# A change to a kernel

A Trainium2 kernel in Tile. Each change is traced through the code before it is run; then its result is given, and at the end why.

## The inputs

From the reference program:

~~~python
D_MODEL = 1024
BATCH = 1
SEQ = 2048
DEPTH = 1
D_MIX = D_MODEL
CONV_CH = D_MIX // 2
CONV_GROUPS = 8
CONV_WIDTH = 31
SB_HEADS = 8
SB_HEAD_DIM = 64
SB_WIDTH = SB_HEADS * SB_HEAD_DIM
Q_BLOCK = 128
D_FF = int(math.ceil((8 * D_MODEL / 3) / 256) * 256)
IN_COLS = 2 * CONV_CH + 3 * SB_WIDTH
EPS = 1e-6
kernel_name = "hymba_conformer_stickbreaking_sandwich"
_drawn_inputs = setup_inputs
def setup_inputs(seed: int = 0) -> dict:
    key = jax.random.key(seed)
    ks = jax.random.split(key, 16)
    nrm = jax.random.normal
    def gain(k, shape):
        return 1.0 + 0.05 * nrm(k, shape, jnp.float32)
    return {
        "x": nrm(ks[0], (BATCH, SEQ, D_MODEL), jnp.float32),
        "g_pre_mix": gain(ks[1], (DEPTH, D_MODEL)),
        "w_in": nrm(ks[2], (DEPTH, D_MODEL, IN_COLS), jnp.float32) * D_MODEL ** -0.5,
        "conv_w": nrm(ks[3], (DEPTH, CONV_WIDTH, 1, CONV_CH), jnp.float32) * CONV_WIDTH ** -0.5,
        "conv_b": 0.02 * nrm(ks[4], (DEPTH, CONV_CH), jnp.float32),
        "conv_ln_g": gain(ks[5], (DEPTH, CONV_CH)),
        "conv_ln_b": 0.02 * nrm(ks[6], (DEPTH, CONV_CH), jnp.float32),
        "attn_norm_g": gain(ks[7], (DEPTH, SB_HEADS, SB_HEAD_DIM)),
        "w_out": nrm(ks[8], (DEPTH, D_MIX, D_MODEL), jnp.float32) * D_MIX ** -0.5,
        "g_post_mix": gain(ks[9], (DEPTH, D_MODEL)),
        "g_pre_ffn": gain(ks[10], (DEPTH, D_MODEL)),
        "w_gate": nrm(ks[11], (DEPTH, D_MODEL, D_FF), jnp.float32) * D_MODEL ** -0.5,
        "w_up": nrm(ks[12], (DEPTH, D_MODEL, D_FF), jnp.float32) * D_MODEL ** -0.5,
        "w_down": nrm(ks[13], (DEPTH, D_FF, D_MODEL), jnp.float32) * D_FF ** -0.5,
        "g_post_ffn": gain(ks[14], (DEPTH, D_MODEL)),
    }
def setup_inputs(seed=0):
    import zlib
    import numpy as np
    out = dict(_drawn_inputs(seed))
    spreads = {}
    factors = {'conv_b': 3.474, 'conv_ln_b': 6.38}
    for name, (base, spread) in spreads.items():
        noise = np.random.default_rng([zlib.crc32(name.encode()), seed]).standard_normal(out[name].shape)
        drawn = base * np.exp(spread * noise) if base else spread * noise
        out[name] = __import__('jax').numpy.asarray(drawn.astype(out[name].dtype))
    for name, factor in factors.items():
        out[name] = (out[name] * factor).astype(out[name].dtype)
    return out
~~~

## The kernel

This version passes the check below.

~~~python
from contextlib import ExitStack
import concourse.bass as bass
import concourse.tile as tile
from concourse import mybir
from concourse.masks import make_identity
from concourse._compat import with_exitstack
F32 = mybir.dt.float32
F32R = mybir.dt.float32r
BF16 = mybir.dt.bfloat16
AF = mybir.ActivationFunctionType
ALU = mybir.AluOpType
AX = mybir.AxisListType
PSUM = bass.MemoryType.PSUM
DRAM = bass.MemoryType.DRAM
P = 128
S = 2048
D = 1024
KT = D // P
CH = 512
CB = CH // P
NH = 8
DH = 64
FF = 2816
NF = FF // P
G = 512
NG = S // G
TT = G // P
CW = 31
PAD = CW - 1
EPS = 1e-6
NEG = -1e30
NOM = 6
NA = 6
PLAN = (
    ("prep", 0, 0, 0, ("scaled", 0, 0, 0)), ("gv", 0, 0, 50), ("qkv", 0, 0, 74, ("scaled", 1, 4, 2)),
    ("prep", 1, 4, 0), ("qkv", 1, 22, 40), ("gv", 1, 10, 20),
    ("mix", 0, 0, 0), ("out", 0, 17, 40, ("scaled", 2, 2, 1)),
    ("prep", 2, 6, 0), ("qkv", 2, 20, 84, ("residual", 0, 2, 2)), ("gv", 2, 14, 48),
    ("mix", 1, 0, 0), ("out", 1, 8, 42, ("scaled", 3, 2, 1)),
    ("prep", 3, 4, 0), ("qkv", 3, 6, 60, ("residual", 1, 2, 2)), ("gv", 3, 4, 34, ("hscaled", 0, 2, 1)),
    ("fprep", 0, 6, 0), ("ffn", 0, 110, 60),
    ("mix", 2, 0, 0), ("out", 2, 10, 0, ("hscaled", 1, 2, 1)),
    ("fprep", 1, 6, 0), ("ffn", 1, 150, 250, ("residual", 2, 5, 3)),
)
LATE = 1.0
class Side:
    def __init__(self, gen, scale=1.0):
        self.gen = gen
        self.scale = scale
        self.pos = 0.0
        self.wait = None
        self.over = False
    def step(self):
        if self.over or (self.wait is not None and not self.wait()):
            return False
        self.wait = None
        try:
            r = next(self.gen)
        except StopIteration:
            self.over = True
            return False
        if callable(r):
            self.wait = r
        else:
            self.pos += r * self.scale
        return True
    def reach(self, pos):
        while self.pos < pos and self.step():
            pass
def beside(main, total, sides):
    starts = [sd.pos for sd, _ in sides]
    now = 0.0
    for r in main:
        if callable(r):
            while not r():
                if not any([sd.step() for sd, _ in sides]):
                    raise RuntimeError("nothing can go on")
            continue
        now += r / total
        for (sd, end), p0 in zip(sides, starts):
            sd.reach(p0 + (end - p0) * min(now, 1.0))
        yield r
@with_exitstack
def layer_kernel(ctx: ExitStack, tc: tile.TileContext, x, g_pre_mix, w_in, conv_w, conv_b, ln_g, ln_b,
                 attn_g, w_out, g_post_mix, g_pre_ffn, w_gate, w_up, w_down, g_post_ffn, out):
    nc = tc.nc
    cp = ctx.enter_context(tc.tile_pool(name="consts", bufs=1))
    dp = ctx.enter_context(tc.tile_pool(name="scratch", bufs=1, space=DRAM))
    wp = ctx.enter_context(tc.tile_pool(name="weights", bufs=2))
    rp = ctx.enter_context(tc.tile_pool(name="rows", bufs=3))
    sp = ctx.enter_context(tc.tile_pool(name="small", bufs=2))
    mm = ctx.enter_context(tc.tile_pool(name="mm", bufs=3, space=PSUM))
    idr = cp.tile([P, P], F32R, name="idr")
    id32 = idr.bitcast(F32)
    nhalf = cp.tile([P, 8], F32, name="nhalf")
    nc.gpsimd.memset(nhalf, -0.5)
    rstd2 = cp.tile([P, S // P], F32, name="rstd2")
    gpm = cp.tile([P, KT], F32, name="gpm")
    nc.sync.dma_start(gpm, g_pre_mix)
    gpf = cp.tile([P, KT], F32, name="gpf")
    nc.sync.dma_start(gpf, g_pre_ffn)
    hd = [dp.tile([P, D], F32, name=f"hd{t}") for t in range(S // P)]
    def const(pool, name, src, shape):
        t = pool.tile(shape, F32, name=name)
        nc.sync.dma_start(t, src)
        return t
    def bank(name):
        return mm.tile([P, G], F32, tag="mm", name=name)
    def ev(name, dt=F32, n=G):
        return rp.tile([P, n], dt, tag="ev", name=name, bufs=4)
    def row(name):
        return rp.tile([P, D], F32, tag="row", name=name, bufs=4)
    def gain(src):
        t = rp.tile([P, D], F32, tag="gain", name="gain", bufs=1)
        nc.sync.dma_start(t, src.partition_broadcast(P))
        return t
    def rstd_of(dst, ss, n, tag="ms"):
        w = dst.shape[-1]
        m = sp.tile([P, 8], F32, tag=tag, name=tag, bufs=4)
        nc.gpsimd.tensor_scalar(m[:, 0:w], ss, 1.0 / n, EPS, ALU.mult, ALU.add)
        nc.gpsimd.tensor_tensor(dst, m[:, 0:w], nhalf[:, 0:w], ALU.pow)
    def rms_of(dst, src):
        ss = sp.tile([P, 1], F32, tag="ss", name="ss", bufs=4)
        nc.scalar.activation(ev("junk", BF16, D), src, AF.Square, accum_out=ss)
        rstd_of(dst, ss, D)
    def load_w(src):
        raw = wp.tile([P, D], F32, tag="raw", name="raw")
        nc.sync.dma_start(raw, src)
        H = wp.tile([P, D], F32R, tag="wH", name="wH", bufs=3)
        nc.scalar.activation(H, raw, AF.Copy)
        L = wp.tile([P, D], F32R, tag="wL", name="wL", bufs=3)
        nc.gpsimd.tensor_tensor(L, raw, H.bitcast(F32), ALU.subtract)
        return H, L
    class Weights:
        def __init__(self, srcs, ahead=2):
            self.srcs = list(srcs)
            self.tiles = []
            self.n = 0
            self.ahead = ahead
        def next(self):
            while len(self.tiles) < min(self.n + 1 + self.ahead, len(self.srcs)):
                self.tiles.append(load_w(self.srcs[len(self.tiles)]))
            self.n += 1
            return self.tiles[self.n - 1]
    def split(ps, H, L):
        nc.scalar.activation(H, ps, AF.Copy)
        nc.vector.tensor_tensor(L, ps, H.bitcast(F32), ALU.subtract)
    def dense(pss, WH, WL, aH, aL):
        for k in range(KT):
            kc = slice(k * P, (k + 1) * P)
            for t, ps in enumerate(pss):
                nc.tensor.matmul(ps, WL[:, kc], aH[t](k), start=k == 0, stop=False)
            for t, ps in enumerate(pss):
                nc.tensor.matmul(ps, WH[:, kc], aH[t](k), start=False, stop=False)
            for t, ps in enumerate(pss):
                nc.tensor.matmul(ps, WH[:, kc], aL[t](k), start=False, stop=k == KT - 1)
    def to_col(rows, k, Hs, Ls, g):
        ps = bank("tps")
        for t in range(TT):
            nc.tensor.transpose(ps[:, t * P:(t + 1) * P], rows[t][:, k * P:(k + 1) * P], id32)
        H = Hs[k // 4][:, k % 4, :]
        nc.scalar.activation(H, ps, AF.Copy, scale=g[:, k:k + 1])
        nc.vector.scalar_tensor_tensor(Ls[k // 4][:, k % 4, :], ps, g[:, k:k + 1], H.bitcast(F32), ALU.mult,
                                       ALU.subtract)
    A = ExitStack()
    M = ExitStack()
    cm = M.enter_context(tc.tile_pool(name="mixed", bufs=1, side="right"))
    cc = ctx.enter_context(tc.tile_pool(name="mixconsts", bufs=1))
    xp = ctx.enter_context(tc.tile_pool(name="acts", bufs=1))
    C = ExitStack()
    fup = C.enter_context(tc.tile_pool(name="hidden", bufs=1))
    vp = C.enter_context(tc.tile_pool(name="conv", bufs=1))
    ap = A.enter_context(tc.tile_pool(name="attn", bufs=2))
    pp = A.enter_context(tc.tile_pool(name="psum", bufs=2, space=PSUM))
    cw = const(cc, "cw", conv_w, [P, CB, CW])
    cb_ = const(cc, "cbias", conv_b, [P, CB])
    lng = const(cc, "lng", ln_g.partition_broadcast(P), [P, CH])
    lnb = const(cc, "lnb", ln_b.partition_broadcast(P), [P, CH])
    ag = const(cc, "ag", attn_g, [P, CB])
    ident = ev("ident")[:, 0:P]
    make_identity(nc, ident)
    nc.vector.tensor_copy(idr, ident)
    msk = cc.tile([P, P], F32R, name="msk")
    m32 = ev("m32")[:, 0:P]
    nc.gpsimd.memset(m32, NEG)
    nc.gpsimd.affine_select(m32, m32, pattern=[[1, P]], compare_op=ALU.is_ge, fill=0.0, base=0,
                            channel_multiplier=-1)
    nc.vector.tensor_copy(msk, m32)
    fold = cc.tile([P, DH], F32, name="fold")
    nc.gpsimd.tensor_tensor(fold, id32[:, 0:DH], id32[:, DH:P], ALU.add)
    one = cc.tile([P, 1], F32, name="one")
    nc.gpsimd.memset(one, 1.0)
    gl = []
    for c in range(CB):
        t = vp.tile([P, PAD + G], F32, name=f"glu{c}")
        nc.gpsimd.memset(t[:, 0:PAD], 0.0)
        gl.append(t)
    qd = {}
    kd = {}
    vd = {}
    yd = {}
    for g in range(NG):
        for h in range(NH):
            qd[h, g] = dp.tile([2, DH, G], F32R, name=f"qd{h}_{g}")
            kd[h, g] = dp.tile([P, G], F32R, name=f"kd{h}_{g}")
        for p in range(CB):
            vd[p, g] = dp.tile([P, 2, G], F32R, name=f"vd{p}_{g}")
        for n in range(KT):
            yd[g] = dp.tile([P, TT, D], F32, name=f"yd{g}")
    done = set()
    def need(*what):
        return lambda: all(w in done for w in what)
    xs = {}
    rows = {}
    def scaled(T):
        r = row("xrow")
        nc.sync.dma_start(r, x[T * P:(T + 1) * P, :])
        rs = sp.tile([P, 1], F32, tag="rs", name="rs", bufs=4)
        rms_of(rs, r)
        nc.vector.tensor_scalar(r, r, rs, None, ALU.mult)
        rows[T] = r
    def hscaled(T):
        r = row("hrow")
        nc.sync.dma_start(r, hd[T])
        nc.vector.tensor_scalar(r, r, rstd2[:, T:T + 1], None, ALU.mult)
        rows["h", T] = r
    def cols(rs, tiles, g):
        for k in range(KT):
            to_col(rs, k, *tiles, g)
            yield 1
    def prep(g):
        xs[g] = xtiles()
        yield from cols([rows[g * TT + t] for t in range(TT)], xs[g], gpm)
    def xtiles():
        Hs, Ls = [], []
        for hf in range(2):
            H = xp.tile([P, 4, G], F32R, tag="xH", name="xH", bufs=2)
            L = xp.tile([P, 4, G], F32R, tag="xL", name="xL", bufs=2)
            Hs.append(H)
            Ls.append(L)
        return Hs, Ls
    base = {"val": 0, "gate": CB, "q": 2 * CB, "k": 3 * CB, "v": 4 * CB}
    def inproj(g, order):
        Hs, Ls = xs[g]
        aH = [lambda k: Hs[k // 4][:, k % 4, :]]
        aL = [lambda k: Ls[k // 4][:, k % 4, :]]
        wts = Weights([w_in[base[kind] + c] for kind, c in order])
        sg = None
        later = None
        for kind, c in order:
            ps = bank("inps")
            dense([ps], *wts.next(), aH, aL)
            if later is not None:
                later()
                later = None
            if kind == "gate":
                sg = ev("sg")
                nc.scalar.activation(sg, ps, AF.Sigmoid)
            elif kind == "val":
                if g > 0:
                    yield need(("taps", g - 1, c))
                    nc.gpsimd.tensor_copy(gl[c][:, 0:PAD], gl[c][:, G:G + PAD])
                nc.vector.tensor_tensor(gl[c][:, PAD:PAD + G], ps, sg, ALU.mult)
            elif kind == "v":
                vs = ev("vs")
                nc.scalar.activation(vs, ps, AF.Copy)
                def later(c=c, vs=vs):
                    pt = bank("vps").rearrange("p (t h d) -> p t h d", t=TT, h=2)
                    for t in range(TT):
                        nc.tensor.transpose(pt[:, t, :, :].rearrange("p h d -> p (h d)"), vs[:, t * P:(t + 1) * P],
                                            id32)
                    for h in range(2):
                        vt = ev("vt", F32R)
                        v4 = vt.rearrange("p (t l d) -> p t l d", t=TT, l=2)
                        split(pt[:, :, h, :], v4[:, :, 0, :], v4[:, :, 1, :])
                        nc.sync.dma_start(vd[c, g][:, h, :].bitcast(F32), vt.bitcast(F32))
                    done.add(("v", g, c))
            else:
                H = ev("qkH", F32R)
                L = ev("qkL", F32R)
                split(ps, H, L)
                for h in range(2):
                    hp = slice(h * DH, (h + 1) * DH)
                    if kind == "q":
                        dsts = (qd[2 * c + h, g][0], qd[2 * c + h, g][1])
                    else:
                        dsts = (kd[2 * c + h, g][0:DH, :], kd[2 * c + h, g][DH:P, :])
                    nc.sync.dma_start(dsts[0].bitcast(F32), H[hp, :].bitcast(F32))
                    nc.sync.dma_start(dsts[1].bitcast(F32), L[hp, :].bitcast(F32))
            if kind != "v":
                done.add((kind, g, c))
            yield 1
        if later is not None:
            later()
    conv = {}
    def taps(g):
        if g > 0:
            yield need(("mix", g - 1))
        acc = vp.tile([P, CB, G], F32, tag="acc", name="acc", bufs=1)
        conv[g] = acc
        for c in range(CB):
            yield need(("val", g, c))
            a = acc[:, c, :]
            tc.keep_in_program_order(
                nc.vector.tensor_scalar(a, gl[c][:, 0:G], cw[:, c, 0:1], cb_[:, c:c + 1], ALU.mult, ALU.add))
            yield 1
            for k in range(1, CW):
                tc.keep_in_program_order(
                    nc.vector.scalar_tensor_tensor(a, gl[c][:, k:k + G], cw[:, c, k:k + 1], a, ALU.mult, ALU.add))
                yield 1
            done.add(("taps", g, c))
        for _ in range(4):
            yield 3
        yield from convnorm(g)
    def convnorm(g):
        acc = conv[g]
        for t in range(TT):
            ts_ = slice(t * P, (t + 1) * P)
            ps = bank("lps")
            for c in range(CB):
                nc.tensor.transpose(ps[:, c * P:(c + 1) * P], acc[:, c, ts_], id32)
            y = vp.tile([P, CH], F32, tag="cy", name="cy", bufs=1)
            nc.scalar.activation(y, ps, AF.Copy)
            st = sp.tile([P, 6], F32, tag="st", name="st")
            nc.vector.bn_stats(st, y)
            mv = sp.tile([P, 3], F32, tag="mv", name="mv")
            nc.vector.bn_aggr(mv[:, 0:2], st)
            rstd_of(mv[:, 2:3], mv[:, 1:2], 1, "msc")
            nc.vector.scalar_tensor_tensor(y, y, mv[:, 0:1], lng, ALU.subtract, ALU.mult)
            nc.vector.scalar_tensor_tensor(y, y, mv[:, 2:3], lnb, ALU.mult, ALU.add)
            s = vp.tile([P, CH], F32, tag="cs", name="cs", bufs=1)
            nc.scalar.activation(s, y, AF.Sigmoid)
            nc.gpsimd.tensor_tensor(s, y, s, ALU.mult)
            for _ in range(4):
                yield 3
            pt = bank("cps").rearrange("p (c t) -> p c t", c=CB)
            for c in range(CB):
                nc.tensor.transpose(pt[:, c, :], s[:, c * P:(c + 1) * P], id32)
            nc.scalar.activation(acc[:, :, ts_], pt, AF.Copy)
        done.add(("conv", g))
    mc = {}
    def mix(g, tiles=None):
        yield need(("conv", g), ("attn", g))
        Hs, Ls = xtiles() if tiles is None else tiles()
        mc[g] = (Hs, Ls)
        for k in range(KT):
            m = conv[g][:, k, :] if k < CB else ma[g, k - CB]
            H = Hs[k // CB][:, k % CB, :]
            nc.scalar.activation(H, m, AF.Copy)
            nc.vector.tensor_tensor(Ls[k // CB][:, k % CB, :], m, H.bitcast(F32), ALU.subtract)
        done.add(("mix", g))
        yield 1
    ma = {}
    pinned = [False]
    def attn(g):
        heads = {}
        def begin(h):
            QH = ap.tile([P, G], F32R, tag="QH", name="QH")
            QL = ap.tile([P, G], F32R, tag="QL", name="QL")
            for i in range(2):
                hp = slice(i * DH, (i + 1) * DH)
                nc.sync.dma_start(QH[hp, :].bitcast(F32), qd[h, g][0].bitcast(F32))
                nc.sync.dma_start(QL[hp, :].bitcast(F32), qd[h, g][1].bitcast(F32))
            return dict(QH=QH, QL=QL, prev=[one] * TT, o=None)
        def fetch(h, c):
            K = ap.tile([P, G], F32R, tag="K", name="K")
            V = ap.tile([P, G], F32R, tag="V", name="V")
            nc.sync.dma_start(K.bitcast(F32), kd[h, c].bitcast(F32))
            nc.sync.dma_start(V.bitcast(F32), vd[h // 2, c][:, h % 2, :].bitcast(F32))
            return dict(h=h, c=c, K=K, V=V, A=[])
        def scores(u, j):
            hd_ = heads[u["h"]]
            diag = u["c"] == g
            w = (j + 1) * P if diag else G
            K = u["K"]
            z = pp.tile([P, G], F32, tag="z", name="z")
            js = slice(j * P, (j + 1) * P)
            mz = nc.tensor.matmul(z[:, 0:w], hd_["QL"][:, js], K[:, 0:w], start=True, stop=False)
            if pinned[0]:
                tc.keep_in_program_order(mz)
            nc.tensor.matmul(z[:, 0:w], hd_["QH"][:, js], K[:, 0:w], start=False, stop=not diag)
            if diag:
                nc.tensor.matmul(z[:, w - P:w], idr, msk, start=False, stop=True)
            om = ap.tile([P, G + 1], F32, tag="om", name="om", bufs=NOM)
            nc.gpsimd.tensor_copy(om[:, G:G + 1], hd_["prev"][j])
            nc.scalar.activation(om[:, G - w:G], z[:, 0:w], AF.Sigmoid, scale=-0.125)
            a = ap.tile([P, G], F32, tag="A", name="A", bufs=NA)
            nc.scalar.activation(a[:, 0:w], z[:, 0:w], AF.Sigmoid, scale=0.125)
            r = om[:, G - w:G + 1][:, ::-1]
            nc.vector.tensor_tensor_scan(r, r, r, one, ALU.mult, ALU.bypass)
            nc.gpsimd.tensor_tensor(a[:, 0:w], a[:, 0:w], om[:, G - w + 1:G + 1], ALU.mult)
            pv = sp.tile([P, 1], F32, tag="pv", name="pv", bufs=8)
            nc.gpsimd.tensor_copy(pv, om[:, G - w:G - w + 1])
            hd_["prev"][j] = pv
            u["A"].append(a)
            return w
        def values(u, b):
            hd_ = heads[u["h"]]
            diag = u["c"] == g
            if hd_["o"] is None:
                hd_["o"] = pp.tile([P, G], F32, tag="o", name="o", bufs=1)
            o = hd_["o"]
            q0 = b * P if diag else 0
            pt = pp.tile([P, G], F32, tag="at", name="at")
            for j in range(q0 // P, TT):
                nc.tensor.transpose(pt[:, j * P:(j + 1) * P], u["A"][j][:, b * P:(b + 1) * P], id32)
            TH = ap.tile([P, G], F32R, tag="TH", name="TH")
            TL = ap.tile([P, G], F32R, tag="TL", name="TL")
            split(pt[:, q0:G], TH[:, q0:G], TL[:, q0:G])
            vb = u["V"][:, b * P:(b + 1) * P]
            nc.tensor.matmul(o[:, q0:G], vb, TL[:, q0:G], start=diag and b == 0, stop=False)
            nc.tensor.matmul(o[:, q0:G], vb, TH[:, q0:G], start=False, stop=u["c"] == 0 and b == TT - 1)
            return G - q0
        pair = {}
        def fold_halves(h):
            p = h // 2
            if h % 2 == 0:
                ot = ap.tile([P, TT, 2, DH], F32, tag="ot", name="ot", bufs=1)
                pair[p] = ot
            ot = pair[p]
            oT = heads[h]["oT"]
            pf = pp.tile([P, TT, DH], F32, tag="at", name="pf")
            for j in range(TT):
                nc.tensor.matmul(pf[:, j, :], oT[:, j * P:(j + 1) * P], fold, start=True, stop=True)
            nc.scalar.activation(ot[:, :, h % 2, :], pf, AF.Copy)
            if h % 2 == 1:
                o3 = ot.rearrange("p t h d -> p (t h) d")
                sq = ap.tile([P, 2 * TT, DH], F32, tag="oT", name="sq", bufs=1)
                nc.scalar.activation(sq, o3, AF.Square)
                ss = sp.tile([P, 2, 8], F32, tag="ss8", name="ss8")
                nc.vector.tensor_reduce(ss[:, 0, :], sq, AX.X, ALU.add)
                rstd_of(ss[:, 1, :], ss[:, 0, :], DH, "msa")
                nc.vector.tensor_tensor(o3, o3, ss[:, 1, :].unsqueeze(2).to_broadcast([P, 2 * TT, DH]), ALU.mult)
        def back(h):
            p = h // 2
            ot = pair[p]
            pt = pp.tile([P, G], F32, tag="at", name="po")
            for j in range(TT):
                nc.tensor.transpose(pt[:, j * P:(j + 1) * P], ot[:, j, :, :].rearrange("p h d -> p (h d)"), id32)
            m = cm.tile([P, G], F32, tag=f"ma{p}", name="ma", bufs=2)
            nc.scalar.activation(m, pt, AF.Copy, scale=ag[:, p:p + 1])
            ma[g, p] = m
        units = [(h, c) for h in range(NH) for c in range(g, -1, -1)]
        last = None
        later = []
        for n in range(len(units) + 1):
            u = None
            if n < len(units):
                h, c = units[n]
                if c == g:
                    yield need(("q", g, h // 2), ("k", g, h // 2), ("v", g, h // 2))
                    heads[h] = begin(h)
                u = fetch(h, c)
            for i in range(TT):
                w = 0
                if u is not None:
                    w += scores(u, i)
                if last is not None:
                    w += values(last, i)
                later = [(k - 1, fn, a) for k, fn, a in later]
                while later and later[0][0] <= 0:
                    _, fn, a = later.pop(0)
                    if fn is back and g > 1:
                        yield need(("mix", g - 2))
                    fn(a)
                yield w
            if last is not None and last["c"] == 0:
                h = last["h"]
                oT = ap.tile([P, G], F32, tag="oT", name="oT", bufs=1)
                nc.scalar.activation(oT, heads[h]["o"], AF.Copy)
                heads[h]["oT"] = oT
                later.append((1, fold_halves, h))
                if h % 2:
                    later.append((4, back, h))
            last = u
        for _, fn, a in later:
            if fn is back and g > 1:
                yield need(("mix", g - 2))
            fn(a)
        done.add(("attn", g))
    def outproj(g):
        def half(i):
            return [lambda k: mc[g][i][k // CB][:, k % CB, :]]
        wts = Weights([w_out[n] for n in range(KT)])
        later = None
        for n in range(KT):
            ps = bank("ops")
            dense([ps], *wts.next(), half(0), half(1))
            if later is not None:
                later()
            yT = ev("yT")
            nc.scalar.activation(yT, ps, AF.Copy)
            def later(n=n, yT=yT):
                pt = bank("yps").rearrange("p (t d) -> p t d", t=TT)
                for t in range(TT):
                    nc.tensor.transpose(pt[:, t, :], yT[:, t * P:(t + 1) * P], id32)
                yb = ev("yb").rearrange("p (t d) -> p t d", t=TT)
                nc.scalar.activation(yb, pt, AF.Copy)
                nc.sync.dma_start(yd[g][:, :, n * P:(n + 1) * P], yb)
            yield 1
        later()
        done.add(("out", g))
    gpo = []
    def residual(T, rows_=None):
        g, t = divmod(T, TT)
        if t == 0:
            gpo.append(gain(g_post_mix))
        y = row("y") if rows_ is None else rows_("y")
        nc.sync.dma_start(y, yd[g][:, t, :])
        r = row("xr2") if rows_ is None else rows_("xr2")
        nc.sync.dma_start(r, x[T * P:(T + 1) * P, :])
        rs = sp.tile([P, 1], F32, tag="rs", name="rs", bufs=4)
        rms_of(rs, y)
        nc.vector.scalar_tensor_tensor(y, y, rs, gpo[-1], ALU.mult, ALU.mult)
        nc.gpsimd.tensor_tensor(y, y, r, ALU.add)
        nc.sync.dma_start(hd[T], y)
        rms_of(rstd2[:, T:T + 1], y)
        if rows_ is not None:
            nc.vector.tensor_scalar(r, y, rstd2[:, T:T + 1], None, ALU.mult)
            rows["h", T] = r
    def ffn(g0, NT, fx, acc, up, banks):
        HT = NT * TT
        aH = [lambda k, t=t: fx[t][0][k // 4][:, k % 4, :] for t in range(NT)]
        aL = [lambda k, t=t: fx[t][1][k // 4][:, k % 4, :] for t in range(NT)]
        srcs = []
        for f in range(NF):
            srcs += [w_gate[f]] + ([w_down[f - 1]] if f else []) + [w_up[f]]
        wts = Weights(srcs + [w_down[NF - 1]])
        def down(u, f):
            uH, uL = u
            WH, WL_ = wts.next()
            for tt in range(HT):
                us = slice(tt * P, (tt + 1) * P)
                for e in range(2):
                    es = slice(e * G, (e + 1) * G)
                    ps = bank("dps")
                    nc.tensor.matmul(ps, uL[:, us], WH[:, es], start=True, stop=False)
                    nc.tensor.matmul(ps, uH[:, us], WH[:, es], start=False, stop=False)
                    nc.tensor.matmul(ps, uH[:, us], WL_[:, es], start=False, stop=True)
                    if f == 0:
                        nc.vector.tensor_copy(acc[tt][:, es], ps)
                    else:
                        nc.vector.tensor_tensor(acc[tt][:, es], ps, acc[tt][:, es], ALU.add)
                if f == NF - 1:
                    tail(tt)
        gm = [None]
        def tail(tt):
            if gm[0] is None:
                gm[0] = gain(g_post_ffn)
            T = g0 * TT + tt
            rs = sp.tile([P, 1], F32, tag="rs", name="rs", bufs=4)
            o = acc[tt]
            rms_of(rs, o)
            r = row("hr2")
            nc.sync.dma_start(r, hd[T])
            nc.vector.scalar_tensor_tensor(o, o, rs, gm[0], ALU.mult, ALU.mult)
            nc.vector.tensor_tensor(r, r, o, ALU.add)
            nc.sync.dma_start(out[T * P:(T + 1) * P, :], r)
        u = None
        for f in range(NF):
            pg = [banks("pg") for _ in range(NT)]
            dense(pg, *wts.next(), aH, aL)
            ss = []
            for t in range(NT):
                s = ev("s")
                nc.scalar.activation(s, pg[t], AF.Sigmoid)
                nc.vector.tensor_tensor(s, s, pg[t], ALU.mult)
                ss.append(s)
            yield 1
            if u is not None:
                down(u, f - 1)
                yield 1
            pu = [banks("pu") for _ in range(NT)]
            dense(pu, *wts.next(), aH, aL)
            uH = up.tile([P, NT * G], F32R, tag="uH", name="uH")
            uL = up.tile([P, NT * G], F32R, tag="uL", name="uL")
            for t in range(NT):
                tc_ = slice(t * G, (t + 1) * G)
                nc.vector.tensor_tensor(ss[t], ss[t], pu[t], ALU.mult)
                nc.scalar.activation(uH[:, tc_], ss[t], AF.Copy)
                nc.vector.tensor_tensor(uL[:, tc_], ss[t], uH[:, tc_].bitcast(F32), ALU.subtract)
            u = (uH, uL)
            yield 1
        down(u, NF - 1)
        yield 1
    fx = {}
    def ffn_in(g):
        fx[g] = xtiles()
        yield from cols([rows["h", g * TT + t] for t in range(TT)], fx[g], gpf)
    gate_bank = [bank]
    def ffn_early(g):
        acc = []
        for i in range(2):
            a2 = cm.tile([P, 2, D], F32, tag="big", name="facc", bufs=2)
            acc += [a2[:, 0, :], a2[:, 1, :]]
        pinned[0] = True
        yield from ffn(g, 1, [fx[g]], acc, fup, lambda name: gate_bank[0](name))
        pinned[0] = False
    qkv = [(kind, c) for c in range(CB) for kind in ("q", "k", "v")]
    gv = [(kind, c) for c in range(CB) for kind in ("gate", "val")]
    def chain(gens):
        for gen in gens:
            yield from gen
    attn_s = Side(chain(attn(g) for g in range(NG)), 1.26e-3)
    taps_s = Side(chain(taps(g) for g in range(NG)))
    fns = {"prep": (prep, 8), "qkv": (lambda g: inproj(g, qkv), 12), "gv": (lambda g: inproj(g, gv), 8),
           "out": (outproj, 8), "mix": (mix, 1), "fprep": (ffn_in, 8), "ffn": (ffn_early, 69)}
    quick = {"scaled": scaled, "hscaled": hscaled, "residual": residual}
    a_pos = t_pos = 0.0
    last = None
    for name, g, da, dt, *mid in PLAN:
        fn, total = fns[name]
        a_pos += da
        t_pos += dt
        todo = []
        for what, q, first, every in mid:
            todo += [(first + every * t, quick[what], q * TT + t) for t in range(TT)]
        def due(n):
            while todo and n >= todo[0][0]:
                _, f_, q = todo.pop(0)
                f_(q)
        due(0)
        n = 0
        main = beside(fn(g), total, [(attn_s, a_pos), (taps_s, t_pos)])
        for r in main:
            n += r
            due(n)
            if attn_s.over and taps_s.over:
                last = main
                break
        due(1e9)
    assert last is not None
    A.close()
    with ExitStack() as E:
        ep = E.enter_context(tc.tile_pool(name="late", bufs=1, reuse_waits="tile"))
        fb = E.enter_context(tc.tile_pool(name="fpsum", bufs=5, space=PSUM, reuse_waits="tile"))
        gate_bank[0] = lambda name: fb.tile([P, G], F32, tag="gu", name=name)
        F = ExitStack()
        er = F.enter_context(tc.tile_pool(name="laterows", bufs=4, reuse_waits="tile"))
        def late():
            return tuple([ep.tile([P, 4, G], F32R, tag=f"late{n}{i}", name=f"late{n}{i}") for i in range(2)]
                         for n in "HL")
        f2 = []
        def finish_mixer():
            yield from mix(NG - 1, late)
            for r in outproj(NG - 1):
                yield r
            def erow(name):
                return er.tile([P, D], F32, tag=name, name=name, bufs=4 if name == "xr2" else 1)
            for t in range(TT):
                hscaled((NG - 2) * TT + t)
                residual((NG - 1) * TT + t, erow)
                yield 1
            f2.append(late())
            yield from cols([rows["h", (NG - 2) * TT + t] for t in range(TT)], f2[0], gpf)
        side = Side(finish_mixer())
        for r in last:
            side.reach(side.pos + r * LATE)
        while side.step():
            pass
        M.close()
        f3 = xtiles()
        for _ in cols([rows["h", (NG - 1) * TT + t] for t in range(TT)], f3, gpf):
            pass
        F.close()
        fo = ctx.enter_context(tc.tile_pool(name="ffnacc", bufs=1, side="right", reuse_waits="tile"))
        fu = E.enter_context(tc.tile_pool(name="ffnu", bufs=2, reuse_waits="tile"))
        acc = [fo.tile([P, D], F32, name=f"facc{t}") for t in range(2 * TT)]
        for _ in ffn(NG - 2, 2, [f2[0], f3], acc, fu, gate_bank[0]):
            pass
    C.close()
def _layout(inputs):
    import numpy as np
    a = {k: np.asarray(v) for k, v in inputs.items()}
    def cols(w):
        w = w.reshape(KT, P, -1, P)
        return np.ascontiguousarray(w.transpose(2, 1, 0, 3)).reshape(-1, P, D)
    def part(v):
        return np.ascontiguousarray(v.reshape(-1, P).T)
    return [
        ("x", a["x"].reshape(S, D)),
        ("g_pre_mix", part(a["g_pre_mix"])),
        ("w_in", cols(a["w_in"])),
        ("conv_w", np.ascontiguousarray(a["conv_w"].reshape(CW, CB, P).transpose(2, 1, 0))),
        ("conv_b", part(a["conv_b"])),
        ("conv_ln_g", a["conv_ln_g"].reshape(CH)),
        ("conv_ln_b", a["conv_ln_b"].reshape(CH)),
        ("attn_norm_g", part(a["attn_norm_g"])),
        ("w_out", cols(a["w_out"])),
        ("g_post_mix", a["g_post_mix"].reshape(D)),
        ("g_pre_ffn", part(a["g_pre_ffn"])),
        ("w_gate", cols(a["w_gate"])),
        ("w_up", cols(a["w_up"])),
        ("w_down", a["w_down"].reshape(NF, P, D)),
        ("g_post_ffn", a["g_post_ffn"].reshape(D)),
    ]
def kernel(**inputs):
    import numpy as _np
    import concourse.bacc as _bacc
    import concourse.tile as _tile
    from concourse import mybir as _mybir
    from concourse.bass_utils import run_bass_kernel_spmd as _run
    nc = _bacc.Bacc("TRN2", target_bir_lowering=False, num_devices=1)
    arrays, args = {}, []
    for name, a in _layout(inputs):
        a = _np.ascontiguousarray(a)
        arrays[f"in_{name}_dram"] = a
        args.append(nc.dram_tensor(f"in_{name}_dram", a.shape, _mybir.dt.from_np(a.dtype), kind="ExternalInput").ap())
    args.append(nc.dram_tensor("out_0_dram", (S, D), _mybir.dt.float32, kind="ExternalOutput").ap())
    with _tile.TileContext(nc, schedule_with_timeline_sim=True) as tc:
        layer_kernel(tc, *args)
    r = _run(nc, [arrays], core_ids=[0])
    return r.results[0]["out_0_dram"].reshape(1, S, D)
~~~

## The check

Each version is built for the chip and then run in the instruction-level simulator with its race detector on. The run must end, and the outputs must be finite and agree with the reference within bounds. A version can fail by a data race, a semaphore race, a deadlock, NaN or inf, wrong values, a read of memory that it has not written, or a refusal by the build. The simulator fills memory that was never written with NaN and refuses most reads of bytes that still belong to an earlier tile. Tile gives a tile its slot at its first write; tiles of one tag take their slots in the order in which the code first writes them, while other ready work may be reordered; a deadlock over slots is found when the kernel is built.

## Change 1, to the kernel above

~~~diff
--- before.py
+++ after.py
@@ -186,8 +186,6 @@
     nc.gpsimd.affine_select(m32, m32, pattern=[[1, P]], compare_op=ALU.is_ge, fill=0.0, base=0,
                             channel_multiplier=-1)
     nc.vector.tensor_copy(msk, m32)
-    fold = cc.tile([P, DH], F32, name="fold")
-    nc.gpsimd.tensor_tensor(fold, id32[:, 0:DH], id32[:, DH:P], ALU.add)
     one = cc.tile([P, 1], F32, name="one")
     nc.gpsimd.memset(one, 1.0)
     gl = []
@@ -198,15 +196,12 @@
     qd = {}
     kd = {}
     vd = {}
-    yd = {}
     for g in range(NG):
         for h in range(NH):
             qd[h, g] = dp.tile([2, DH, G], F32R, name=f"qd{h}_{g}")
             kd[h, g] = dp.tile([P, G], F32R, name=f"kd{h}_{g}")
         for p in range(CB):
             vd[p, g] = dp.tile([P, 2, G], F32R, name=f"vd{p}_{g}")
-        for n in range(KT):
-            yd[g] = dp.tile([P, TT, D], F32, name=f"yd{g}")
     done = set()
     def need(*what):
         return lambda: all(w in done for w in what)
@@ -419,10 +414,10 @@
                 pair[p] = ot
             ot = pair[p]
             oT = heads[h]["oT"]
-            pf = pp.tile([P, TT, DH], F32, tag="at", name="pf")
+            pf = pp.tile([P, TT, 2, DH], F32, tag="at", name="pf")
             for j in range(TT):
-                nc.tensor.matmul(pf[:, j, :], oT[:, j * P:(j + 1) * P], fold, start=True, stop=True)
-            nc.scalar.activation(ot[:, :, h % 2, :], pf, AF.Copy)
+                nc.tensor.transpose(pf[:, j, :, :].rearrange("p l d -> p (l d)"), oT[:, j * P:(j + 1) * P], id32)
+            nc.vector.tensor_reduce(ot[:, :, h % 2, :], pf.rearrange("p t l d -> p t d l"), AX.X, ALU.add)
             if h % 2 == 1:
                 o3 = ot.rearrange("p t h d -> p (t h) d")
                 sq = ap.tile([P, 2 * TT, DH], F32, tag="oT", name="sq", bufs=1)
@@ -478,36 +473,41 @@
                 yield need(("mix", g - 2))
             fn(a)
         done.add(("attn", g))
-    def outproj(g):
-        def half(i):
-            return [lambda k: mc[g][i][k // CB][:, k % CB, :]]
+    ys = {}
+    def outproj(g, rows_):
+        Hs, Ls = mc[g]
         wts = Weights([w_out[n] for n in range(KT)])
-        later = None
-        for n in range(KT):
-            ps = bank("ops")
-            dense([ps], *wts.next(), half(0), half(1))
-            if later is not None:
-                later()
-            yT = ev("yT")
-            nc.scalar.activation(yT, ps, AF.Copy)
-            def later(n=n, yT=yT):
-                pt = bank("yps").rearrange("p (t d) -> p t d", t=TT)
+        for e in range(2):
+            es = slice(e * G, (e + 1) * G)
+            for kp in range(CB):
+                WH, WL = wts.next()
                 for t in range(TT):
-                    nc.tensor.transpose(pt[:, t, :], yT[:, t * P:(t + 1) * P], id32)
-                yb = ev("yb").rearrange("p (t d) -> p t d", t=TT)
-                nc.scalar.activation(yb, pt, AF.Copy)
-                nc.sync.dma_start(yd[g][:, :, n * P:(n + 1) * P], yb)
-            yield 1
-        later()
+                    us = slice(t * P, (t + 1) * P)
+                    ps = bank("ops")
+                    for i in range(2):
+                        k = 2 * kp + i
+                        H, L = (h[k // CB][:, k % CB, us] for h in (Hs, Ls))
+                        wc = slice(i * G, (i + 1) * G)
+                        nc.tensor.matmul(ps, L, WH[:, wc], start=i == 0, stop=False)
+                        nc.tensor.matmul(ps, H, WH[:, wc], start=False, stop=False)
+                        nc.tensor.matmul(ps, H, WL[:, wc], start=False, stop=i == 1)
+                    if kp == 0:
+                        nc.scalar.activation(rows_[t][:, es], ps, AF.Copy)
+                    else:
+                        nc.vector.tensor_tensor(rows_[t][:, es], ps, rows_[t][:, es], ALU.add)
+                yield 1
+        ys[g] = rows_
         done.add(("out", g))
+    def big():
+        t = [cm.tile([P, 2, D], F32, tag="big", name="big", bufs=2) for _ in range(2)]
+        return [t[i // 2][:, i % 2, :] for i in range(TT)]
     gpo = []
-    def residual(T, rows_=None):
+    def residual(T, keep=False):
         g, t = divmod(T, TT)
         if t == 0:
             gpo.append(gain(g_post_mix))
-        y = row("y") if rows_ is None else rows_("y")
-        nc.sync.dma_start(y, yd[g][:, t, :])
-        r = row("xr2") if rows_ is None else rows_("xr2")
+        y = ys[g][t]
+        r = row("xr2")
         nc.sync.dma_start(r, x[T * P:(T + 1) * P, :])
         rs = sp.tile([P, 1], F32, tag="rs", name="rs", bufs=4)
         rms_of(rs, y)
@@ -515,9 +515,9 @@
         nc.gpsimd.tensor_tensor(y, y, r, ALU.add)
         nc.sync.dma_start(hd[T], y)
         rms_of(rstd2[:, T:T + 1], y)
-        if rows_ is not None:
-            nc.vector.tensor_scalar(r, y, rstd2[:, T:T + 1], None, ALU.mult)
-            rows["h", T] = r
+        if keep:
+            nc.vector.tensor_scalar(y, y, rstd2[:, T:T + 1], None, ALU.mult)
+            rows["h", T] = y
     def ffn(g0, NT, fx, acc, up, banks):
         HT = NT * TT
         aH = [lambda k, t=t: fx[t][0][k // 4][:, k % 4, :] for t in range(NT)]
@@ -551,10 +551,10 @@
             rs = sp.tile([P, 1], F32, tag="rs", name="rs", bufs=4)
             o = acc[tt]
             rms_of(rs, o)
+            nc.gpsimd.tensor_tensor(o, o, gm[0], ALU.mult)
             r = row("hr2")
             nc.sync.dma_start(r, hd[T])
-            nc.vector.scalar_tensor_tensor(o, o, rs, gm[0], ALU.mult, ALU.mult)
-            nc.vector.tensor_tensor(r, r, o, ALU.add)
+            nc.vector.scalar_tensor_tensor(r, o, rs, r, ALU.mult, ALU.add)
             nc.sync.dma_start(out[T * P:(T + 1) * P, :], r)
         u = None
         for f in range(NF):
@@ -589,10 +589,7 @@
         yield from cols([rows["h", g * TT + t] for t in range(TT)], fx[g], gpf)
     gate_bank = [bank]
     def ffn_early(g):
-        acc = []
-        for i in range(2):
-            a2 = cm.tile([P, 2, D], F32, tag="big", name="facc", bufs=2)
-            acc += [a2[:, 0, :], a2[:, 1, :]]
+        acc = big()
         pinned[0] = True
         yield from ffn(g, 1, [fx[g]], acc, fup, lambda name: gate_bank[0](name))
         pinned[0] = False
@@ -604,7 +601,7 @@
     attn_s = Side(chain(attn(g) for g in range(NG)), 1.26e-3)
     taps_s = Side(chain(taps(g) for g in range(NG)))
     fns = {"prep": (prep, 8), "qkv": (lambda g: inproj(g, qkv), 12), "gv": (lambda g: inproj(g, gv), 8),
-           "out": (outproj, 8), "mix": (mix, 1), "fprep": (ffn_in, 8), "ffn": (ffn_early, 69)}
+           "out": (lambda g: outproj(g, big()), 8), "mix": (mix, 1), "fprep": (ffn_in, 8), "ffn": (ffn_early, 69)}
     quick = {"scaled": scaled, "hscaled": hscaled, "residual": residual}
     a_pos = t_pos = 0.0
     last = None
@@ -636,20 +633,17 @@
         fb = E.enter_context(tc.tile_pool(name="fpsum", bufs=5, space=PSUM, reuse_waits="tile"))
         gate_bank[0] = lambda name: fb.tile([P, G], F32, tag="gu", name=name)
         F = ExitStack()
-        er = F.enter_context(tc.tile_pool(name="laterows", bufs=4, reuse_waits="tile"))
+        er = F.enter_context(tc.tile_pool(name="laterows", bufs=1, reuse_waits="tile"))
         def late():
             return tuple([ep.tile([P, 4, G], F32R, tag=f"late{n}{i}", name=f"late{n}{i}") for i in range(2)]
                          for n in "HL")
         f2 = []
         def finish_mixer():
             yield from mix(NG - 1, late)
-            for r in outproj(NG - 1):
-                yield r
-            def erow(name):
-                return er.tile([P, D], F32, tag=name, name=name, bufs=4 if name == "xr2" else 1)
+            yield from outproj(NG - 1, [er.tile([P, D], F32, name=f"y{t}") for t in range(TT)])
             for t in range(TT):
                 hscaled((NG - 2) * TT + t)
-                residual((NG - 1) * TT + t, erow)
+                residual((NG - 1) * TT + t, True)
                 yield 1
             f2.append(late())
             yield from cols([rows["h", (NG - 2) * TT + t] for t in range(TT)], f2[0], gpf)
@@ -675,6 +669,9 @@
     def cols(w):
         w = w.reshape(KT, P, -1, P)
         return np.ascontiguousarray(w.transpose(2, 1, 0, 3)).reshape(-1, P, D)
+    def halves(w):
+        w = w.reshape(CB, 2, P, 2, G)
+        return np.ascontiguousarray(w.transpose(3, 0, 2, 1, 4)).reshape(-1, P, D)
     def part(v):
         return np.ascontiguousarray(v.reshape(-1, P).T)
     return [
@@ -686,7 +683,7 @@
         ("conv_ln_g", a["conv_ln_g"].reshape(CH)),
         ("conv_ln_b", a["conv_ln_b"].reshape(CH)),
         ("attn_norm_g", part(a["attn_norm_g"])),
-        ("w_out", cols(a["w_out"])),
+        ("w_out", halves(a["w_out"])),
         ("g_post_mix", a["g_post_mix"].reshape(D)),
         ("g_pre_ffn", part(a["g_pre_ffn"])),
         ("w_gate", cols(a["w_gate"])),
~~~

### Trace

1. Hunks in order.
 - `fold` is removed; `fold_halves` now transposes into `pf` [P,TT,2,DH] (tag "at") and reduces on VectorE.
 - The DRAM tiles `yd` are removed.
 - `outproj(g, rows_)` accumulates into caller-supplied SBUF rows, stored as `ys[g]`. It uses bank tag "mm" and the "wH"/"wL" weights.
 - `big()` makes two `cm` tiles [P,2,D], tag "big", bufs=2.
 - `residual(T, keep)` takes `y = ys[g][t]`; `xr2` always comes from tag "row" (bufs=4).
 - The FFN `tail` reorders the gain multiply and the add.
 - `ffn_early` takes `acc = big()`, and PLAN's "out" takes `big()`.
 - Late rows: four `er` tiles `y0..y3`, bufs=1.
 - The host layout of `w_out` becomes `halves`.

2. `fold_halves`. `pf` is TT*2*DH = 512 fp32, exactly one bank. Each fp32 transpose of `oT[:, j*P:(j+1)*P]` writes 128 columns (l d). The view "p t l d -> p t d l" reduced over X sums l=0 and l=1, which is the removed product with `fold`. The output `ot[:, :, h % 2, :]` is [P,4,64], matching. VectorE may read PSUM and write fp32 to SBUF. Four transposes in one bank accumulate nothing across each other. This closes.

3. Layout. `halves` reshapes rows as (CB,2,P) and columns as (2,G), then orders (e,kp,p,i,col). Tile index e*4+kp holds the rows of k=2*kp+i in columns i*G. The code uses `k = 2 * kp + i`, `wc = slice(i * G, (i + 1) * G)` and iterates e outer, kp inner, so the indices match. In the matmul the lhsT is [K, 128 tokens] and the rhs [K, 512], giving [tokens, 512 columns]. `start=i == 0` is true only on the first of six matmuls and `stop=i == 1` on the last product. The kp==0 copy writes before the later kp add reads. Values close.

4. `tail`. `rms_of(rs, o)` reads o before the GPSIMD multiply by the gain. Then r = o*rs + r, the same formula. `gm[0]` is an SBUF row and GPSIMD touches no PSUM. This closes.

5. Tag "big" has two slots. Its users in code order are:
 - `out 0`, two tiles, read by `residual 0` within `qkv 2`;
 - `out 1`, two tiles, read by `residual 1` within `qkv 3`;
 - `ffn 0` acc, finished by its `tail`;
 - `out 2`, two tiles, read by `residual 2`;
 - `ffn 1` acc, two tiles.
 For the first four the readers of the previous pair are traced before the next pair's first write. For the last pair, PLAN reads `("ffn", 1, 150, 250, ("residual", 2, 5, 3))`, so T=8,9,10,11 are due at n=5,8,11,14. Does acc get its first write earlier?

6. Counting the yields of `ffn` by hand:
 - f=0: gate gives n=1; no down; up gives n=2.
 - f=1: gate gives n=3; `down(u, 0)` runs, then n=4; up gives n=5, and `residual(8)` is traced.
 - f=2: gate gives n=6, down gives n=7, up gives n=8, and `residual(9)` is traced.
 `down(u, 0)` executes `nc.vector.tensor_copy(acc[tt][:, es], ps)`, the first write of acc, before any `residual` of group 2. Both "big" slots still hold `ys[2]`. Slot 0 holds rows 0 and 1, so it needs residuals 8 and 9; slot 1 needs 10 and 11.

7. Can the scheduler run the residuals ahead of the blocked copy? Ready work may be reordered, so program position alone does not settle it. Blocked state: the acc[0] copy waits for slot 0. The dps tiles are in tag "mm" with bufs=3. `down(u, 0)` needs eight; three are filled and none can be evacuated.

 `residual(8)` needs a gain slot (freed by the `ffn 0` tail), a "row" slot, and "ev" for junk. In the "ev" order its junk follows `s` of f=1, whose pg bank was requested before the dps tiles. So `residual(8)` can run early.

8. `residual(9)` also needs an "ev" junk, through `nc.scalar.activation(ev("junk", BF16, D), src, AF.Square, accum_out=ss)` with src = y. In "ev" order, the `s = ev("s")` of f=2 (n=6) comes before it. That `s` is first written by the Sigmoid of `pg` for f=2. During PLAN `gate_bank[0]` is `bank`, so that pg is an "mm" tile behind the eight dps tiles of `down(u, 0)` and the pu of f=1.

 The cycle is: acc[0] copy → slot 0 release → junk of `residual(9)` → `s` of f=2 → pg of f=2 → dps banks → acc[0] copy. Every edge is a slot or a tag-order edge, and no reorder removes one.

9. Could the loop break earlier and pull all residuals in with `due(1e9)` before `s` of f=2? That needs both `attn_s.over` and `taps_s.over` at n≤5.
 - Attention 3 alone is 8*(2560+3*4096)*1.26e-3 ≈ 150 position units. The total is about 351.
 - PLAN's attention sum before this entry is 247 and rises by 150*n/69, so it ends near n≈48.
 - Taps total about 736 against 552 + 250*n/69, near n≈51.
 So the break comes far too late, and residuals 8 to 11 are traced at 5, 8, 11 and 14 as counted. In the passing code `residual` took y from `row("y")` filled by DMA from `yd`, so "big" carried only facc and the same PLAN offsets did not matter.

10. A second place, `finish_mixer`. `hscaled` holds rows 8..11 in tag "row" (bufs=4) until `cols` reads them. At t=3 all four slots hold hrow tiles, and then `r = row("xr2")` in `residual(15)` needs a fifth. It can only follow the release by `cols`, whose `tps` banks sit in the "mm" order behind dps tiles of later `last` steps. Those dps tiles depend on `s` tiles queued in "ev" behind the second junk of `residual(15)`. That junk waits on xr2. With `side` advancing one step per `last` step, this looks like another cycle, met later in the program.

11. Remaining: `y = ys[g][t]` in the late phase is written by `outproj` before `residual`. `keep` scales y after `hd[T]` is stored from it, with order tracked by Tile. The late pool shrinks from five 4 KiB rows to four, so space is no concern.

12. Weighing. Arithmetic, layout and operands close. The reuse of "big" by `out 2` and then the `ffn 1` accumulator, while `residual 2` stays scheduled at n=5,8,11,14, forms a slot cycle through tags "mm" and "ev". It holds on every schedule because tag order fixes it. The one in step 10 lies behind it. The forecast is a deadlock, which the build should find.

Verdict before the run: it deadlocks (chance of passing: 4 in 100).

### Result

The version deadlocked.

~~~text
DeadlockException: Deadlock detected!
Tile gain_19574 (needed by I-19575, InstDMACopy from kernel.py::115) is waiting for a slot of tag 'gain' (without tag= or offset=, a tile's tag is its name) of pool 'rows' (bufs=1); all of that tag's slots are held by gain_14806.
Tile dps_14631 (needed by I-14632, InstMatmult from kernel.py::537) is waiting for a slot of tag 'mm' of pool 'mm' (bufs=3); all of that tag's slots are held by dps_14616, dps_14621, dps_14626.
Tile wH_14721 (needed by I-14722, InstActivation from kernel.py::130) is waiting for a slot of tag 'wH' (without tag= or offset=, a tile's tag is its name) of pool 'weights' (bufs=3); all of that tag's slots are held by wH_14440, wH_14530, wH_14612.
Tile big_14338 (needed by I-14620, InstTensorCopy from kernel.py::541) is waiting for a slot of tag 'big' (without tag= or offset=, a tile's tag is its name) of pool 'mixed' (bufs=2); all of that tag's slots are held by big_13621, big_13622.
Tile K_15049 (needed by I-15051, InstDMACopy from kernel.py::363) is waiting for a slot of tag 'K' (without tag= or offset=, a tile's tag is its name) of pool 'attn' (bufs=2); all of that tag's slots are held by K_14662, K_14862.
Tile raw_14900 (needed by I-14901, InstDMACopy from kernel.py::128) is waiting for a slot of tag 'raw' (without tag= or offset=, a tile's tag is its name) of pool 'weights' (bufs=2); all of that tag's slots are held by raw_14719, raw_14827.
Tile QH_16252 (needed by I-16254, InstDMACopy from kernel.py::357) is waiting for a slot of tag 'QH' (without tag= or offset=, a tile's tag is its name) of pool 'attn' (bufs=2); all of that tag's slots are held by QH_14656, QH_15491.
Tile QL_16253 (needed by I-16255, InstDMACopy from kernel.py::358) is waiting for a slot of tag 'QL' (without tag= or offset=, a tile's tag is its name) of pool 'attn' (bufs=2); all of that tag's slots are held by QL_14657, QL_15492.
[cut]
~~~

## Trying a fix

Steps 6 and 8 found it: `big_14338`, first written by copy I-14620, waits on `big_13621` and `big_13622`, which `out 2` left for late residuals; `dps_14631` waits behind `dps_14616`, `dps_14621`, `dps_14626`. Group 2's residuals must precede `down(u, 0)`. Step 10's cycle needs `xr2` outside "row".

~~~diff
--- before.py
+++ after.py
@@ -41,5 +41,5 @@
     ("fprep", 0, 6, 0), ("ffn", 0, 110, 60),
     ("mix", 2, 0, 0), ("out", 2, 10, 0, ("hscaled", 1, 2, 1)),
-    ("fprep", 1, 6, 0), ("ffn", 1, 150, 250, ("residual", 2, 5, 3)),
+    ("fprep", 1, 6, 0), ("ffn", 1, 150, 250, ("residual", 2, 0, 1)),
 )
 LATE = 1.0
@@ -508,5 +508,5 @@
             gpo.append(gain(g_post_mix))
         y = ys[g][t]
-        r = row("xr2")
+        r = keep() if keep else row("xr2")
         nc.sync.dma_start(r, x[T * P:(T + 1) * P, :])
         rs = sp.tile([P, 1], F32, tag="rs", name="rs", bufs=4)
@@ -644,5 +644,5 @@
             for t in range(TT):
                 hscaled((NG - 2) * TT + t)
-                residual((NG - 1) * TT + t, True)
+                residual((NG - 1) * TT + t, lambda: er.tile([P, D], F32, name="xr2"))
                 yield 1
             f2.append(late())
~~~

Residuals 8 to 11 now fall due at n=0, 1, 2 and 3, and `down(u, 0)` is traced only after n=3, so both "big" slots can drain first. In the late phase `xr2` has its own slot while the four `hrow` tiles fill "row". The late pool holds four `y` tiles and one `xr2`, 20 KiB per partition, as in the passing kernel. A further hidden slot cycle remains the chief risk, but the other tag orders match the passing code. Chance of passing: 87 in 100.

The patched version passed the check.

The run confirms the schedule change: the patch cures the fault for the check (not run on a chip). It gives up the spread of group 2's residuals over n=5 to 14; a separate tag for the accumulators is another place, its space unchecked. "Step 10's cycle needs `xr2` outside "row"" is false: by step 9's positions no such cycle forms, and no run tested the `xr2` hunks alone. "the other tag orders match the passing code" is false too: change 1 took `yT` and `yb` out of "ev", `yps` out of "mm" and `y` out of "row", and the patch moves the junk tiles of group 2's residuals forward in "ev". "Group 2's residuals must precede `down(u, 0)`" is too strict: that order is enough, but a reader traced later is safe where nothing it needs waits for the blocked copy, as step 7 found for `residual(8)`.

## Why change 1 failed

Slots of one tag go out in the order in which the code first writes its tiles, so every reader of the old rows must be able to finish without the new tile's write. PLAN's offsets decide that here. In the passing kernel they were harmless because `y` was a `row("y")` loaded from `yd`, and "big" carried only `facc`.

On a chip. The build stops while the instructions are being ordered, so no program exists and nothing reaches a chip.

The trace in hindsight. The forecast was right, and by the real cause: steps 6 and 8 decide the case. The message settles the "big" and "mm" links and, by `gain_14806`, step 7's finding that `residual(8)` can start. Step 8's "ev" link is read from the code. Its "Every edge is a slot or a tag-order edge" is not exact: `s` of f=2 waits for `pg` of f=2 because the Sigmoid reads it, a data dependence, which no reorder removes either.

Step 10 is false in "Those dps tiles depend on `s` tiles queued in "ev" behind the second junk of `residual(15)`". By step 9's positions the loop breaks at n=51, so mix falls at n=52, `outproj` at 53 to 60, and `residual(15)` at 64. The last `s`, f=21, is traced by n=63; the only later dps, those of `down(u, 21)` at n=66, use it. No such cycle follows here, as read from the code (the change was not run with its first fault alone mended), and step 12's "The one in step 10 lies behind it" falls with it. The patched version takes that `xr2` from the late pool, so it has no fifth "row" tile at that point.

To carry over. When a change keeps a value in a rotating SBUF slot instead of reloading it from DRAM, list the tag's next user and check that the schedule traces every reader of the old value before that user's first write. If it does not, follow the tags those late readers need back to the blocked write.
